# A change to a kernel

A Trainium2 kernel in raw Bass. Each change is traced through the code before it is run; then its result is given, and at the end why.

## The inputs

From the reference program:

~~~python
D_MODEL = 2048
BATCH = 1
SEQ = 256
DEPTH = 1
SB_HEADS = 4
SB_HEAD_DIM = 256
SB_WIDTH = SB_HEADS * SB_HEAD_DIM
Q_BLOCK = 128
K_BLOCK = 128
GM_GROUPS = 4
GM_CHUNK = 128
GM_WIDTH = 512
GM_GROUP_DIM = GM_WIDTH // GM_GROUPS
S5_WIDTH = 512
S5_GROUP_DIM = 16
S5_GROUPS = S5_WIDTH // S5_GROUP_DIM
S5_STATE = 64
S5_DT_MIN = 1e-3
S5_DT_MAX = 1e-1
N_BRANCH = 3
MEM_LEN = 256
X_HEADS = 4
X_HEAD_DIM = 128
X_WIDTH = X_HEADS * X_HEAD_DIM
FFN_HIDDEN = ((8 * D_MODEL + 3 * 256 - 1) // (3 * 256)) * 256
RMS_EPS = 1e-6
OFF_Q = SB_WIDTH
OFF_K = OFF_Q + SB_WIDTH
OFF_V = OFF_K + SB_WIDTH
OFF_GM = OFF_V + 2 * GM_WIDTH
OFF_S5 = OFF_GM + S5_WIDTH
N_IN = OFF_S5 + N_BRANCH * D_MODEL
kernel_name = "hybrid_sb_gmlp_s5_gated_block"
~~~

The reference program's inputs, by name, type and shape:

~~~text
x: float32 [1, 256, 2048]
mem: float32 [1, 256, 2048]
mix_pre_gain: float32 [1, 2048]
mix_post_gain: float32 [1, 2048]
w_in: float32 [1, 2048, 10752]
gm_v_gain: float32 [1, 512]
gm_w_s: float32 [1, 4, 128, 128]
gm_b_s: float32 [1, 4, 128]
s5_lam_re: float32 [1, 32, 64]
s5_lam_im: float32 [1, 32, 64]
s5_log_dt: float32 [1, 32]
s5_b_re: float32 [1, 32, 64, 16]
s5_b_im: float32 [1, 32, 64, 16]
s5_c_re: float32 [1, 32, 16, 64]
s5_c_im: float32 [1, 32, 16, 64]
s5_d: float32 [1, 512]
s5_w_glu: float32 [1, 512, 1024]
w_br_a: float32 [1, 1024, 2048]
w_br_b: float32 [1, 512, 2048]
w_br_c: float32 [1, 512, 2048]
w_out: float32 [1, 2048, 2048]
xattn_pre_gain: float32 [1, 2048]
xattn_post_gain: float32 [1, 2048]
mem_gain: float32 [1, 2048]
w_xq: float32 [1, 2048, 512]
w_xkv: float32 [1, 2048, 1024]
w_xo: float32 [1, 512, 2048]
ffn_pre_gain: float32 [1, 2048]
ffn_post_gain: float32 [1, 2048]
w_ffn_in: float32 [1, 2048, 11264]
w_ffn_out: float32 [1, 5632, 2048]
~~~

## The kernel

This version passes the check below. Parts that the changes do not touch are left out, as marked.

~~~python
from contextlib import ExitStack
import math
import concourse.bass as bass
from concourse import mybir
F32 = mybir.dt.float32
F32R = mybir.dt.float32r
BF16 = mybir.dt.bfloat16
ACT = mybir.ActivationFunctionType
ALU = mybir.AluOpType
AX = mybir.AxisListType
P = 128
HALVES = 2
SEQ = P * HALVES
D = 2048
NC = 512
KT = D // P
UK = 2
RING = 4
CU = KT // UK
# ... lines 20 to 24 left out
FFN = 5632
OFF_GATES = 3072 + 1024 + 512
OFF_S5 = 3072 + 1024
EPS = 1e-6
U_S5, U_PRE, U_PROJ, U_MID, U_GLU, U_GATE = 0, 8, 32, 96, 104, 108
U_BR, U_OUT, U_MK, U_XQ, U_MV = 172, 204, 236, 244, 252
U_XO, U_FI, U_FO, U_END = 260, 268, 444, 532
# ... lines 32 to 45 stand in the diff
TWO_PI = 2 * math.pi
PI_A = 6.28125
PI_B = 0.0019350051879882812
PI_C = TWO_PI - PI_A - PI_B
ROUND = 1.5 * 2 ** 23
PI_MAX = 3.1415925
class Chain:
    def __init__(self, engine, sem):
        self.engine, self.sem, self.count, self.offset = engine, sem, 0, 0
    def enter(self, reg, first, per):
        self.entered, self.per = self.count, per
        self.offset = (reg - first) * per if first else reg * per
    def leave(self, n):
        assert self.count - self.entered == self.per, (self.count - self.entered, self.per)
        self.count, self.offset = self.entered + n * self.per, 0
    def link(self, instruction):
        instruction.then_inc(self.sem, 1)
        self.count += 1
        self.engine.wait_ge(self.sem, self.offset + self.count)
def trunk(nc, units, x, x_t, mem, mem_t, columns, gm_ws_t, s5_b_t, s5_c_t, gm_v_gain,
          mix_post_gain, xattn_post_gain, ffn_post_gain, out):
    with ExitStack() as ctx:
        base = (nc.sbuf_base + 31) // 32 * 32
        KB = 1024
        def at(name, kb, shape, dt=F32):
            return nc.alloc_sbuf_tensor_at(name, [P] + shape, dt, offset=base + int(kb * KB))
        def ps(name, shape):
            return ctx.enter_context(nc.psum_tensor(name, shape, F32))
        def sem(name):
            return ctx.enter_context(nc.semaphore(name))
        raw = at("raw", 0, [RING, UK, NC])
        w_hi = at("w_hi", 16, [RING, UK, NC], F32R)
        w_lo = at("w_lo", 32, [RING, UK, NC], F32R)
        xT_hi = at("xT_hi", 48, [KT, SEQ], F32R)
        xT_lo = at("xT_lo", 64, [KT, SEQ], F32R)
# ... lines 81 to 156 left out
        hT_hi = at("hT_hi", 80, [FFN // P, SEQ], F32R)
        hT_lo = at("hT_lo", 124, [FFN // P, SEQ], F32R)
        silu_g = at("silu_g", 168, [HALVES, NC])
        hb = at("hb", 172, [HALVES, NC])
        hT_st = at("hT_st", 176, [HALVES, 4, 4, 32])
        h_blk = at("h_blk", 196, [HALVES, 4, 4, 32])
        xg = at("xg", 140, [HALVES, 4, 4, P])
# ... lines 164 to 169 stand in the diff
        ident = at("ident", 204.5, [P])
        lt = at("lt", 205, [P])
        gt = at("gt", 205.5, [P])
        le = at("le", 206, [P])
        ones = at("ones", 206.5, [P])
        cols = at("cols", 207, [P])
        ss = at("ss", 207.5, [4, HALVES, 4])
        inv = at("inv", 207.625, [8, HALVES])
# ... lines 178 to 181 left out
        acc = ps("acc", [P, HALVES, NC])
        side = ps("side", [P, 4, NC])
        tr = ps("tr", [P, 2, NC])
        def bank(b, h):
            return acc[:, h] if b == 0 else tr[:, h] if b == 3 else side[:, 2 * (b - 1) + h]
        w_landed = [sem(f"w_landed{i}") for i in range(RING)]
        hi_ready, lo_ready, unit_used = sem("hi_ready"), sem("lo_ready"), sem("unit_used")
        acc0_full = sem("acc0_full")
        acc_taken = [sem("acc0_taken"), sem("acc1_taken")]
        turned, turn_hi, turn_lo = sem("turned"), sem("turn_hi"), sem("turn_lo")
        inv_ready, rstd_ready = sem("inv_ready"), sem("rstd_ready")
# ... lines 193 to 218 left out
        mg_ready, xres_landed, gain_landed, mq_landed, m_raw_landed, mq_squared = (
            sem("mg_ready"), sem("xres_landed"), sem("gain_landed"), sem("mq_landed"), sem("m_raw_landed"),
            sem("mq_squared"))
        h_blocked = sem("h_blocked")
# ... lines 223 to 228 stand in the diff
        squared, x1_ready, x2_ready = sem("squared"), sem("x1_ready"), sem("x2_ready")
        k_turned, kx_ready, q_turned, qx_ready = sem("k_turned"), sem("kx_ready"), sem("q_turned"), sem("qx_ready")
        xz_done, xmax_ready, xexp_done, xp_ready, p_turned, pT_ready, xo_done, xo_hi, xo_lo = (
            sem("xz_done"), sem("xmax_ready"), sem("xexp_done"), sem("xp_ready"), sem("p_turned"),
            sem("pT_ready"), sem("xo_done"), sem("xo_hi"), sem("xo_lo"))
        y3_part, y3_std, out_ready, out_landed = sem("y3_part"), sem("y3_std"), sem("out_ready"), sem("out_landed")
        block = ctx.enter_context(nc.Block())
# ... lines 236 to 238 left out
        @block.sync
        def _(sp_):
            def load(u, slot):
                if not isinstance(u, int) or u >= RING:
                    sp_.wait_ge(lo_ready, u - (RING - 1))
                src = units[u] if isinstance(u, int) else units[bass.ds(u, 1)].rearrange("o p n -> (o p) n")
                sp_.dma_start(raw[:, slot].rearrange("p a b -> p (a b)"), src).then_inc(w_landed[slot], 16)
# ... lines 246 to 250 left out
            sp_.dma_start(x_raw[:, 1], x_t[0][:, SEQ:]).then_inc(xT_landed[0], 16)
            sp_.dma_start(raw[:, 0, 1], units[0][:, NC:]).then_inc(w_landed[0], 16)
            sp_.dma_start(x_raw[:, 2], x_t[1][:, 0:SEQ]).then_inc(xa_landed[1], 16)
            sp_.dma_start(raw[:, 1, 0], units[1][:, 0:NC]).then_inc(wa_landed[1], 16)
            sp_.dma_start(x_raw[:, 3], x_t[1][:, SEQ:]).then_inc(xT_landed[1], 16)
            sp_.dma_start(raw[:, 1, 1], units[1][:, NC:]).then_inc(w_landed[1], 16)
            for j in range(2, RING):
                load_x_turned(j)
                load(j, j)
            for j in range(RING, CU):
                load_x_turned(j)
                load(j, j % RING)
# ... lines 263 to 282 stand in the diff
            sp_.wait_ge(out_landed, 16 * len(OUT_PARTS))
        @block.gpsimd
        def _(pool):
# ... lines 286 to 368 left out
            g.dma_start(post_gain3[:], ffn_post_gain[0:1].to_broadcast([P, D])).then_inc(gain_landed, 16)
        @block.scalar
        def _(act):
# ... lines 372 to 375 left out
            def split(ub, qb, j):
                u = ub + j
                if isinstance(u, int) and u >= U_END:
                    return
                act.wait_ge(w_landed[j % RING], (qb + j // RING + 1) * 16)
# ... lines 381 to 412 stand in the diff
                else:
                    act.wait_ge(unit_used, u_last + 1)
            def take(g, u_last, dst, func, norm=None, b=0):
                for h in range(HALVES):
                    wait_acc(h, g, u_last)
                    src = bank(b, h)
                    d = dst(h)
                    if len(d.shape) == 3:
                        src = src.rearrange("p (b c) -> p b c", c=P)
                    a_.activation(d, src, func, scale=r_of(norm, h) if norm is not None else 1.0).then_inc(acc_taken[h], 1)
            def square(g, u_last, n, col, before, b=0):
                for h in range(HALVES):
                    wait_acc(h, g, u_last)
                    a_.activation(junk[:], bank(b, h), ACT.Square,
                                  accum_out=ss[:, n % 4, h, bass.ds(col, 1)]).then_inc(squared, 1)
                    act.wait_ge(squared, before + (h + 1))
# ... lines 429 to 444 left out
            def hidden_hi(i):
                act.wait_ge(hT_turned, i * 256)
                ks = bass.ds(i * 4 - 4, 4)
                a_.activation(hT_hi[:, ks].rearrange("p k (g c) -> p k g c", c=32),
                              hT_st[:].rearrange("p h b k c -> p k (h b) c"), ACT.Copy).then_inc(hT_hi_ready, 1)
# ... lines 450 to 708 left out
            act.wait_ge(rstd_ready, 6)
            def gate_half(i):
                for h in range(HALVES):
                    wait_acc(h, i * 2 + G_FI, i * 16 + (U_FI + 7))
                    a_.activation(silu_g[:, h], acc[:, h], ACT.Silu, scale=r_of(N_X2, h)).then_inc(acc_taken[h], 1)
            gate_half(0)
            for j in range(8, 16):
                if j == 9:
                    act.wait_ge(s_ready, 1)
                    a_.activation(S_hi[:].rearrange("p m q t -> p (m q t)"), S_f[:].rearrange("p m q t -> p (m q t)"),
                                  ACT.Copy).then_inc(s_hi, 1)
# ... lines 720 to 757 stand in the diff
        def _(dve):
            own = Chain(dve, dve_own)
            v_ = nc.vector
            def split(ub, j):
                u = ub + j
                if isinstance(u, int) and u >= U_END:
                    return
                s = j % RING
                dve.wait_ge(hi_ready, u + 1)
                v_.tensor_tensor(w_lo[:, s], raw[:, s], w_hi[:, s].bitcast(F32), ALU.subtract).then_inc(lo_ready, 1)
            def split_at(slot, v, hi=w_hi, lo=w_lo):
                dve.wait_ge(hi_ready, v + 1)
# ... lines 770 to 806 stand in the diff
                else:
                    dve.wait_ge(unit_used, u_last + 1)
            def turn_lo_parts(t, dst_hi, dst_lo, k0, gain=None, k0_gain=None):
                for b in range(2):
                    dve.wait_ge(turn_hi, t + b + 1)
                    if gain is None:
                        ks = bass.ds(k0 + 2 * b, 2)
                        last = v_.tensor_tensor(dst_lo[:, ks].rearrange("p k t -> p (k t)"), tr[:, b],
                                                dst_hi[:, ks].rearrange("p k t -> p (k t)").bitcast(F32), ALU.subtract)
                    else:
                        for k in range(2):
                            ks = bass.ds(k0 + (2 * b + k), 1)
                            last = v_.scalar_tensor_tensor(
# ... lines 820 to 823 left out
            def hidden_turn(i):
                if i == 1:
                    for h in range(HALVES):
                        dve.wait_ge(acc_taken[h], i * 2 + G_FI)
                else:
                    dve.wait_ge(hb_ready, i - 1)
                for h in range(HALVES):
                    last = v_.transpose(h_blk[:, h].rearrange("p a k c -> p k a c"),
                                        hb[:, h].rearrange("p (k a c) -> p k a c", k=4, a=4))
                last.then_inc(h_blocked, 1)
            def hidden_lo(i):
                dve.wait_ge(hT_hi_ready, i)
                ks = bass.ds(i * 4 - 4, 4)
                v_.tensor_tensor(hT_lo[:, ks].rearrange("p k (g c) -> p k g c", c=32),
                                 hT_st[:].rearrange("p h b k c -> p k (h b) c"),
                                 hT_hi[:, ks].rearrange("p k (g c) -> p k g c", c=32).bitcast(F32),
                                 ALU.subtract).then_inc(hT_ready, 1)
# ... lines 841 to 847 left out
            def gained(sq, dst, gain, col, b=0, norm=None):
                for h in range(HALVES):
                    dve.wait_ge(squared, sq + h)
                    if norm is not None and h == 1:
                        inverse(norm, D, 0)
                    v_.tensor_tensor(dst[:, h, bass.ds(col, NC)], bank(b, h), gain[:, bass.ds(col, NC)],
                                     ALU.mult).then_inc(acc_taken[h], 1)
# ... lines 855 to 1193 left out
            MX, NB, SUM, INV = range(4)
# ... lines 1195 to 1302 left out
            def x_sums_lo():
                dve.wait_ge(s_hi, 1)
                v_.tensor_tensor(S_lo[:].rearrange("p m q t -> p (m q t)"), S_f[:].rearrange("p m q t -> p (m q t)"),
                                 S_hi[:].rearrange("p m q t -> p (m q t)").bitcast(F32), ALU.subtract).then_inc(s_lo, 1)
            def product_first(h):
                wait_acc(h, G_FI + 1, U_FI + 15)
                dve.wait_ge(acc_taken[h], G_FI + 1)
                v_.scalar_tensor_tensor(hb[:, h], bank(1, h), rstd[:, N_X2, h:h + 1], silu_g[:, h],
                                        ALU.mult, ALU.mult).then_inc(acc_taken[h], 1)
            for j in range(8, 16):
                if j == 8:
# ... lines 1314 to 1332 stand in the diff
                for h in range(HALVES):
                    dve.wait_ge(acc_taken[h], i * 2 + (G_FI + 2))
# ... lines 1335 to 1400 stand in the diff
                    if half == h:
                        v_.scalar_tensor_tensor(xres[:, h, c0:c1], yg3[:, h, c0:c1], rstd[:, N_Y3, h:h + 1],
                                                xres[:, h, c0:c1], ALU.mult, ALU.add).then_inc(out_ready, 1)
        @block.tensor
        def _(pe):
            def chunk(ub, j0, g, units, hi, lo, side_step=None, first=True, last=True, k0=0, b=0, lag=1):
                for j in range(units):
                    s = (j0 + j) % RING
                    pe.wait_ge(lo_ready, ub + (j0 + j + 1))
                    for h in range(HALVES):
                        if first and j == 0 and lag:
                            pe.wait_ge(acc_taken[h], g + (1 - lag))
                        tok = slice(h * P, (h + 1) * P)
                        for k in range(UK):
                            kt = k0 + UK * j + k
                            begin, end = first and j == 0 and k == 0, last and j == units - 1 and k == UK - 1
# ... lines 1417 to 1636 left out
            for h in range(HALVES):
                pe.wait_ge(acc_taken[h], G_FI)
                for j in range(CU):
# ... lines 1640 to 1644 left out
                    mm = half_unit(0, h, xT_hi, xT_lo, UK * j, whi[:, j % RING], wlo[:, j % RING], j == 0, j == CU - 1)
                    if h == 1:
                        mm.then_inc(unit_used, 1)
                    elif j == CU - 1:
                        mm.then_inc(acc0_full, 1)
# ... lines 1650 to 1653 left out
            chunk(U_FI, CU, G_FI + 1, CU, xT_hi, xT_lo, b=1, lag=2)
            def pair_product(v, dst, hi, lo, begin, end):
                pe.wait_ge(lo_ready, v + 1)
                whi, wlo = w_hi[:, v % RING], w_lo[:, v % RING]
                for q in range(2):
                    pe.matmul(dst, hi(q), whi[:, q], start=(begin and q == 0), stop=False)
# ... lines 1660 to 1725 stand in the diff
    import concourse.bacc as _bacc
    from concourse import mybir as _mybir
    from concourse.bass_utils import run_bass_kernel_spmd as _run
    x = {name: _np.asarray(a) for name, a in inputs.items()}
    def column_chunk(w, col, k0=0, k1=None):
        part = w[0, k0 * P:None if k1 is None else k1 * P, col:col + NC]
        return part.reshape(-1, UK, P, NC).transpose(0, 2, 1, 3).reshape(-1, P, UK * NC)
    w_in = x["w_in"]
    gate = [column_chunk(w_in, OFF_GATES + c * NC) for c in range(12)]
    order = [column_chunk(w_in, OFF_S5), gate[8], gate[9], gate[10]]
    order += [column_chunk(w_in, c * NC) for c in range(8)]
    order += [gate[11]] + [column_chunk(x["s5_w_glu"], c * NC) for c in range(2)] + gate[:8]
    for i in range(4):
        order += [column_chunk(x[name], i * NC) for name in ("w_br_a", "w_br_b", "w_br_c")]
# ... lines 1740 to 1754 stand in the diff
        return a.reshape(-1, P).T
    def pair_column(a):
        return a.reshape(S5_PAIRS, 2 * STATE).T
# ... lines 1758 to 1764 left out
    for r, (b_part, c_part) in enumerate((("s5_b_re", "s5_c_re"), ("s5_b_im", "s5_c_im"))):
# ... lines 1766 to 1778 left out
    for name, a in laid.items():
        a = _np.ascontiguousarray(a)
        arrays[f"in_{name}"] = a
        args.append(nc.dram_tensor(f"in_{name}", a.shape, _mybir.dt.from_np(a.dtype), kind="ExternalInput").ap())
    args.append(nc.dram_tensor("out_0", (1, SEQ, D), F32, kind="ExternalOutput").ap())
# ... lines 1784 to 1786 left out
~~~

## The check

Each version is built for the chip and then run in the instruction-level simulator with its race detector on. The run must end, and the outputs must be finite and agree with the reference within bounds. A version can fail by a data race, a semaphore race, a deadlock, NaN or inf, wrong values, a read of memory that it has not written, or a refusal by the build. The simulator fills memory that was never written with NaN and refuses most reads of bytes that still belong to an earlier tile. The race detector takes semaphore waits and drains, with what follows from them, as order. Queue order serves between TensorE's matmuls and transposes, except in the row-tile case below; on another engine it does not order a compute instruction's write after an earlier compute instruction's read, whatever the distance. It also counts as data races, when nothing orders them, two engines on one PSUM bank and 32-partition quadrant, reads included; two matmuls from different row tiles of one tiling mode into one bank and quadrant; and two Pool instructions in which different Q7 cores both read or both write the same 16 partitions, the cores being counted from each operand's start partition. A wait on an engine's compute instruction covers its earlier compute instructions. Most reads of SBUF or PSUM bytes last written under another tensor's name are refused, padding included.

## Change 1, to the kernel above

~~~diff
--- before.py
+++ after.py
@@ -32,14 +32,51 @@
 G_S5, G_PRE, G_PROJ, G_MID, G_GLU, G_GATE, G_BR, G_OUT, G_MK, G_XQ, G_MV, G_XO, G_FI, G_FO = (
     0, 1, 4, 12, 13, 15, 23, 35, 39, 40, 41, 42, 46, 68)
 T_GLU, T_BR, T_X1 = 0, 2, 10
-FI_LOADS, FI_SPLITS, W_SPLITS = 16, 19, 7
-S_FI, S_FO, S_END = 284, 474, 562
-def pair_base(i):
+FI_SPLITS, FO_SPLITS, PAIRED = 19, 53, 3
+S_FI, S_FO, S_END = 284, 474, 580
+def late_units():
+    loads, steps = [], {}
+    free, rounds = [S_FI - 3 + k for k in range(RING)], [S_FI // RING] * RING
+    slot, pairs = 0, 0
+    def load():
+        nonlocal slot
+        s, slot = slot, (slot + 1) % RING
+        rounds[s] += 1
+        loads.append((S_FI + len(loads), s, free[s]))
+        return s, rounds[s] * 16
+    def plain(count):
+        for _ in range(count):
+            s, landed = load()
+            v = S_FI + len(steps)
+            steps[v] = ("plain", 0, 0, (s,), (landed,))
+            free[s] = v + 1
+    def pair():
+        nonlocal slot, pairs
+        v = S_FI + len(steps)
+        slots, landed = zip(*[load() for _ in range(4)])
+        for k in range(7):
+            steps[v + k] = ("pair", k, pairs, slots, landed)
+        for s, done in zip(slots, (7, 3, 5, 6)):
+            free[s] = v + done
+        slot, pairs = (slot + 1) % RING, pairs + 1
+    for _ in range(10):
+        plain(6)
+        pair()
+        plain(6)
+    for count in (12, 8, 4):
+        plain(count)
+        pair()
+    plain(8)
+    for count in (8, 8, 4):
+        plain(count)
+        pair()
+    plain(12)
+    assert len(steps) == S_END - S_FI
+    return loads, steps
+LATE_LOADS, LATE_STEPS = late_units()
+B11, B12, B22, B21 = range(4)
+def body_base(i):
     return S_FI + FI_SPLITS * (i - 1)
-def pair_slot(i, k):
-    return (k + i - 1) % RING
-def plain_slot(i, d):
-    return (d + i) % RING
 N_X, N_GM, N_Y1, N_MEM, N_X1, N_Y2, N_X2, N_Y3 = range(8)
 C_MIX, C_XAT, C_MEM, C_FFN, C_LRE, C_LIM, C_LDT, C_D, C_BS, C_END = 0, 16, 32, 48, 64, 80, 96, 112, 116, 120
 OUT_PARTS = ((0, 0, 1024), (0, 1024, 2048), (1, 0, 512), (1, 512, 1024), (1, 1024, 1536), (1, 1536, 2048))
@@ -164,6 +201,11 @@
         S_f = at("S_f", 156, [4, 2, P])
         S_hi = at("S_hi", 120, [4, 2, P], F32R)
         S_lo = at("S_lo", 164, [4, 2, P], F32R)
+        h_f = at("h_f", 48, [4, SEQ])
+        H_f = at("H_f", 52, [4, 2, P])
+        H_hi = [at(f"H_hi{k}", kb, [4, 2, P], F32R) for k, kb in enumerate((72, 168, 176))]
+        H_lo = [at(f"H_lo{k}", kb, [4, 2, P], F32R) for k, kb in enumerate((76, 172, 196))]
+        last_sum = at("last_sum", 168, [HALVES, NC])
         yg3 = at("yg3", 48, [HALVES, D])
         post_gain3 = at("post_gain3", 64, [D])
         junk = at("junk", 202.5, [NC])
@@ -223,6 +265,7 @@
         x2_scaled, s_ready, s_hi, s_lo = sem("x2_scaled"), sem("s_ready"), sem("s_hi"), sem("s_lo")
         t_ready, p1_copied, u_part, u_done, silu_ready, hb_ready = (
             sem("t_ready"), sem("p1_copied"), sem("u_part"), sem("u_done"), sem("silu_ready"), sem("hb_ready"))
+        hs_ready, hs_hi, hs_lo = sem("hs_ready"), sem("hs_hi"), sem("hs_lo")
         hT_turned, hT_hi_ready, hT_ready = sem("hT_turned"), sem("hT_hi_ready"), sem("hT_ready")
         y2_part, y2_std, x2_turned, x2_hi, x2_lo = (
             sem("y2_part"), sem("y2_std"), sem("x2_turned"), sem("x2_hi"), sem("x2_lo"))
@@ -263,20 +306,12 @@
             for j in range(CU, CU + 4):
                 load(j, j % RING)
                 load_x(j - CU)
-            with sp_.Fori(CU // RING + 1, (U_FI + FI_LOADS) // RING) as i:
+            with sp_.Fori(CU // RING + 1, S_FI // RING) as i:
                 for slot in range(RING):
                     load(i * RING + slot, slot)
-            def load_late(u, slot, splits):
+            for u, slot, splits in LATE_LOADS:
                 sp_.wait_ge(lo_ready, splits)
                 sp_.dma_start(raw[:, slot].rearrange("p a b -> p (a b)"), units[u]).then_inc(w_landed[slot], 16)
-            for i in range(1, 11):
-                u, v = U_FI + FI_LOADS * i, pair_base(i)
-                for k in range(4):
-                    load_late(u + k, pair_slot(i, k), v - 3 + k)
-                for d in range(12):
-                    load_late(u + 4 + d, plain_slot(i, d), v + (3, 5, 6, 7)[d] if d < 4 else v + d + 4)
-            for q in range(U_END - U_FO):
-                load_late(U_FO + q, (S_FO + q) % RING, S_FO + q - 3)
             for k, (h, c0, c1) in enumerate(OUT_PARTS):
                 sp_.wait_ge(out_ready, k + 1)
                 sp_.dma_start(out_v[:, h, c0:c1], xres[:, h, c0:c1]).then_inc(out_landed, 16)
@@ -381,32 +416,21 @@
                 if not isinstance(u, int) or u >= RING:
                     act.wait_ge(unit_used, u - (RING - 1))
                 a_.activation(w_hi[:, j % RING], raw[:, j % RING], ACT.Copy).then_inc(hi_ready, 1)
-            def split_at(slot, round_, v, dst=w_hi, need=None):
-                act.wait_ge(w_landed[slot], round_ * 16)
-                act.wait_ge(unit_used, v - (RING - 1) if need is None else need)
-                a_.activation(dst[:, v % RING], raw[:, slot], ACT.Copy).then_inc(hi_ready, 1)
             def split_first(j, need, dst=w_hi):
-                split_at(j % RING, U_FI // RING + j // RING + 1, U_FI + j, dst, need)
-            def split_out(q):
-                if q < U_END - U_FO:
-                    split_at((S_FO + q) % RING, U_FO // RING + q // RING + 1, S_FO + q)
-            def split_in(i, j):
-                if j >= FI_SPLITS:
-                    if i == 10:
-                        split_out(j - FI_SPLITS)
-                    else:
-                        split_in(i + 1, j - FI_SPLITS)
+                act.wait_ge(w_landed[j % RING], (U_FI // RING + j // RING + 1) * 16)
+                act.wait_ge(unit_used, need)
+                a_.activation(dst[:, j % RING], raw[:, j % RING], ACT.Copy).then_inc(hi_ready, 1)
+            def split_late(v):
+                if v >= S_END:
                     return
-                v, turn = pair_base(i) + j, (U_FI + FI_LOADS * i) // RING + 1
-                if j >= W_SPLITS:
-                    d = j - W_SPLITS
-                    split_at(plain_slot(i, d), turn + 1 + d // RING, v)
-                elif j in (0, 4, 5):
-                    split_at(pair_slot(i, {0: 0, 4: 2, 5: 3}[j]), turn, v)
+                kind, k, n, slots, landed = LATE_STEPS[v]
+                block = 0 if kind == "plain" else (B11, B11, B12, B11, B22, B21, B11)[k]
+                if kind == "plain" or k in (0, 4, 5):
+                    act.wait_ge(w_landed[slots[block]], landed[block])
                 else:
-                    act.wait_ge(t_ready, 4 * i - 4 + {1: 1, 2: 2, 3: 3, 6: 4}[j])
-                    act.wait_ge(unit_used, v - (RING - 1))
-                    a_.activation(w_hi[:, v % RING], raw[:, pair_slot(i, 1 if j == 2 else 0)], ACT.Copy).then_inc(hi_ready, 1)
+                    act.wait_ge(t_ready, 4 * n + {1: 1, 2: 2, 3: 3, 6: 4}[k])
+                act.wait_ge(unit_used, v - (RING - 1))
+                a_.activation(w_hi[:, v % RING], raw[:, slots[block]], ACT.Copy).then_inc(hi_ready, 1)
             def wait_acc(h, g, u_last):
                 if h == 0:
                     act.wait_ge(acc0_full, g + 1)
@@ -720,38 +744,56 @@
                 if j < 12:
                     split_first(j + RING, U_FI + j + 1)
                 else:
-                    split_in(1, j - 12)
+                    split_late(U_FI + j + RING)
             def ffn_in(i):
                 for j in range(FI_SPLITS):
-                    if j == 8:
-                        act.wait_ge(unit_used, pair_base(i) + 1)
+                    if j == 12:
+                        act.wait_ge(unit_used, body_base(i) + 7)
                         if i == 1:
                             act.wait_ge(acc_taken[1], G_FI + 2)
                         else:
                             act.wait_ge(hb_ready, i - 1)
                         a_.activation(silu_g[:, 0], side[:, 2], ACT.Copy).then_inc(p1_copied, 1)
-                    if j == 13:
+                    if j == 15:
+                        hidden_hi(i)
+                    if j == 17:
                         for h in range(HALVES):
                             act.wait_ge(acc_taken[h], i * 2 + (G_FI + 1))
                             a_.activation(silu_g[:, h], silu_g[:, h], ACT.Silu, scale=r_of(N_X2, h)).then_inc(silu_ready, 1)
-                    split_in(i, j + RING)
-                    if j == 14:
-                        hidden_hi(i)
+                    split_late(body_base(i) + j + RING)
             for i in range(1, 11):
                 ffn_in(i)
             preload(3, ACT.Sqrt)
-            for n in range(4):
-                for j in range(22 * n, 22 * n + 22):
-                    if j == 14:
-                        hidden_hi(11)
-                    if j == 22 * n + 21 and n < 3:
-                        square(G_FO + n, S_FO + j, N_Y3, n, 34 + 2 * n, n % 2)
-                    split_out(j + RING)
+            def y3_square(n, h, src):
+                act.wait_ge(acc_taken[h], G_FO + n + 1)
+                a_.activation(junk[:], src, ACT.Square, accum_out=ss[:, N_Y3 % 4, h, n:n + 1]).then_inc(squared, 1)
+                act.wait_ge(squared, 34 + 2 * n + h + 1)
+            for q in range(2 * FO_SPLITS):
+                pair, r = q // FO_SPLITS, q % FO_SPLITS
+                if q in (4, 7, 21):
+                    k = (4, 7, 21).index(q)
+                    if k == 1:
+                        act.wait_ge(h_blocked, 11)
+                    if k == 2:
+                        act.wait_ge(hT_ready, 11)
+                    act.wait_ge(hs_ready, k + 1)
+                    a_.activation(H_hi[k][:].rearrange("p m q t -> p (m q t)"), H_f[:].rearrange("p m q t -> p (m q t)"),
+                                  ACT.Copy).then_inc(hs_hi, 1)
+                if q == 15:
+                    hidden_hi(11)
+                if q in (45, 94):
+                    act.wait_ge(unit_used, S_FO + (39 if pair == 0 else 88))
+                    act.wait_ge(hs_ready, 3)
+                    act.wait_ge(hs_lo, 3)
+                    a_.activation(yg3[:, 0, 2 * pair * NC:(2 * pair + 1) * NC], side[:, 2], ACT.Copy).then_inc(p1_copied, 1)
+                if q in (51, 57, 102):
+                    n = {51: 0, 57: 1, 102: 2}[q]
+                    for h in range(HALVES):
+                        y3_square(n, h, yg3[:, h, n * NC:(n + 1) * NC])
+                split_late(S_FO + q + RING)
             act.wait_ge(y3_part, 1)
             for h in range(HALVES):
-                wait_acc(h, G_FO + 3, S_END - 1)
-                a_.activation(junk[:], bank(1, h), ACT.Square, accum_out=ss[:, N_Y3 % 4, h, 3:4]).then_inc(squared, 1)
-                act.wait_ge(squared, 41 + h)
+                y3_square(3, h, last_sum[:, h])
                 a_.activation(rstd[:, N_Y3, h:h + 1], ss[:, N_Y3 % 4, h, 3:4], ACT.Sqrt, scale=1.0 / D,
                               bias=inv[:, N_Y3, h:h + 1]).then_inc(y3_std, 1)
         @block.vector
@@ -770,37 +812,33 @@
                 v_.tensor_tensor(lo[:, v % RING], raw[:, slot], hi[:, v % RING].bitcast(F32), ALU.subtract).then_inc(lo_ready, 1)
             def split_first(j, hi=w_hi, lo=w_lo):
                 split_at(j % RING, U_FI + j, hi, lo)
-            def split_out(q):
-                if q < U_END - U_FO:
-                    split_at((S_FO + q) % RING, S_FO + q)
-            def split_in(i, j):
-                if j >= FI_SPLITS:
-                    if i == 10:
-                        split_out(j - FI_SPLITS)
-                    else:
-                        split_in(i + 1, j - FI_SPLITS)
+            def difference(dst, minuend, subtrahend):
+                v_.tensor_tensor(raw[:, dst], raw[:, minuend], raw[:, subtrahend], ALU.subtract).then_inc(t_ready, 1)
+            def split_late(v):
+                if v >= S_END:
                     return
-                turn = 16 * ((U_FI + FI_LOADS * i) // RING + 1)
-                b11, b12, b22, b21 = (pair_slot(i, k) for k in range(4))
-                def difference(n, dst, minuend, subtrahend):
-                    if n > 1:
-                        dve.wait_ge(t_ready, 4 * i - 5 + n)
-                    v_.tensor_tensor(raw[:, dst], raw[:, minuend], raw[:, subtrahend], ALU.subtract).then_inc(t_ready, 1)
-                if j == 1:
-                    dve.wait_ge(lo_ready, pair_base(i) + 1)
-                    dve.wait_ge(w_landed[b12], turn)
-                    difference(1, b11, b12, b11)
-                    dve.wait_ge(w_landed[b22], turn)
-                    difference(2, b12, b22, b12)
-                if j == 2:
-                    dve.wait_ge(lo_ready, pair_base(i) + 2)
-                    difference(3, b11, b22, b11)
-                if j == 5:
-                    dve.wait_ge(lo_ready, pair_base(i) + 4)
-                    dve.wait_ge(w_landed[b21], turn)
-                    difference(4, b11, b21, b11)
-                slot = plain_slot(i, j - W_SPLITS) if j >= W_SPLITS else (b11, b11, b12, b11, b22, b21, b11)[j]
-                split_at(slot, pair_base(i) + j)
+                kind, k, n, slots, landed = LATE_STEPS[v]
+                if kind == "plain":
+                    split_at(slots[0], v)
+                    return
+                b11, b12, b22, b21 = slots
+                if k == 1:
+                    dve.wait_ge(lo_ready, v)
+                    dve.wait_ge(w_landed[b12], landed[B12])
+                    difference(b11, b12, b11)
+                    dve.wait_ge(w_landed[b22], landed[B22])
+                    dve.wait_ge(t_ready, 4 * n + 1)
+                    difference(b12, b22, b12)
+                if k == 2:
+                    dve.wait_ge(lo_ready, v)
+                    dve.wait_ge(t_ready, 4 * n + 2)
+                    difference(b11, b22, b11)
+                if k == 5:
+                    dve.wait_ge(lo_ready, v - 1)
+                    dve.wait_ge(t_ready, 4 * n + 3)
+                    dve.wait_ge(w_landed[b21], landed[B21])
+                    difference(b11, b21, b11)
+                split_at((b11, b11, b12, b11, b22, b21, b11)[k], v)
             def wait_acc(h, g, u_last):
                 if h == 0:
                     dve.wait_ge(acc0_full, g + 1)
@@ -1314,19 +1352,15 @@
                     x_sums()
                 if j == 10:
                     x_sums_lo()
-                if j == 15:
-                    dve.wait_ge(rstd_ready, 6)
-                    product_first(0)
                 if j < 12:
                     split_first(j + RING)
                 else:
-                    split_in(1, j - 12)
+                    split_late(U_FI + j + RING)
             def up_sum(i, h):
                 if h == 0:
-                    dve.wait_ge(acc0_full, i * 2 + G_FI + 2)
+                    dve.wait_ge(acc0_full, G_FI + 2 + i)
                 else:
-                    dve.wait_ge(unit_used, pair_base(i + 1))
-                    dve.wait_ge(u_done, i)
+                    dve.wait_ge(unit_used, body_base(i + 1))
                 v_.tensor_tensor(hb[:, h], bank(1, h), hb[:, h], ALU.add).then_inc(acc_taken[h], 1)
             def hidden_product(i):
                 dve.wait_ge(silu_ready, 2 * i)
@@ -1335,66 +1369,118 @@
                     last = v_.scalar_tensor_tensor(hb[:, h], hb[:, h], rstd[:, N_X2, h:h + 1], silu_g[:, h], ALU.mult, ALU.mult)
                 last.then_inc(hb_ready, 1)
             def gate_sum(i, h):
-                if h == 0:
-                    dve.wait_ge(acc0_full, i * 2 + G_FI + 1)
-                else:
-                    dve.wait_ge(unit_used, pair_base(i) + 13)
+                dve.wait_ge(unit_used, body_base(i) + 12 + h)
+                if h == 1:
+                    dve.wait_ge(u_done, i)
                 v_.tensor_tensor(silu_g[:, h], acc[:, h], silu_g[:, h], ALU.add).then_inc(acc_taken[h], 1)
+            def sum_p6(m, first, second):
+                dve.wait_ge(p1_copied, m)
+                v_.tensor_tensor(second, tr[:, 1], first, ALU.add).then_inc(u_part, 1)
+            def sums_p7_p5(m, second, third):
+                dve.wait_ge(u_part, 3 * m - 2)
+                v_.tensor_tensor(third, tr[:, 0], second, ALU.add).then_inc(u_part, 1)
+                dve.wait_ge(u_part, 3 * m - 1)
+                v_.tensor_tensor(second, side[:, 3], second, ALU.add).then_inc(u_part, 1)
+            def sum_p5(m, third, fourth):
+                dve.wait_ge(u_part, 3 * m)
+                v_.tensor_tensor(fourth, side[:, 3], third, ALU.add).then_inc(u_done, 1)
             def ffn_in(i):
                 for j in range(FI_SPLITS):
-                    if j == 4:
+                    if j == 0:
                         if i == 1:
+                            dve.wait_ge(rstd_ready, 6)
+                            product_first(0)
                             product_first(1)
                         else:
+                            up_sum(i - 1, 0)
                             up_sum(i - 1, 1)
-                    if j == 5 and i > 1:
+                    if j == 1 and i > 1:
                         hidden_product(i - 1)
-                    if j == 6:
+                    if j == 2:
                         hidden_turn(i)
-                    if j == 9:
-                        dve.wait_ge(unit_used, pair_base(i) + 4)
+                    if j == 13:
+                        dve.wait_ge(unit_used, body_base(i) + 10)
                         dve.wait_ge(h_blocked, i)
-                        dve.wait_ge(p1_copied, i)
-                        v_.tensor_tensor(hb[:, 0], tr[:, 1], silu_g[:, 0], ALU.add).then_inc(u_part, 1)
-                    if j == 10:
-                        dve.wait_ge(u_part, 3 * i - 2)
-                        v_.tensor_tensor(silu_g[:, 1], tr[:, 0], hb[:, 0], ALU.add).then_inc(u_part, 1)
-                        dve.wait_ge(u_part, 3 * i - 1)
-                        v_.tensor_tensor(hb[:, 0], side[:, 3], hb[:, 0], ALU.add).then_inc(u_part, 1)
-                    if j == 11:
-                        dve.wait_ge(u_part, 3 * i)
-                        v_.tensor_tensor(hb[:, 1], side[:, 3], silu_g[:, 1], ALU.add).then_inc(u_done, 1)
-                    if j == 12:
+                        sum_p6(i, silu_g[:, 0], hb[:, 0])
+                    if j == 14:
+                        sums_p7_p5(i, hb[:, 0], silu_g[:, 1])
+                    if j == 15:
+                        sum_p5(i, silu_g[:, 1], hb[:, 1])
                         gate_sum(i, 0)
+                    if j == 16:
                         gate_sum(i, 1)
-                    if j == 18:
-                        up_sum(i, 0)
-                    split_in(i, j + RING)
-                    if j == 14:
+                    if j == 17:
                         hidden_lo(i)
+                    split_late(body_base(i) + j + RING)
             for i in range(1, 11):
                 ffn_in(i)
-            for n in range(4):
-                for j in range(22 * n, 22 * n + 22):
-                    if j == 0:
-                        up_sum(10, 1)
-                    if j == 1:
-                        hidden_product(10)
-                    if j == 2:
-                        hidden_turn(11)
-                    if j == 15:
-                        hidden_lo(11)
-                    if j == 22 * n + 21 and n < 3:
-                        if n == 0:
-                            dve.wait_ge(gain_landed, 48)
-                        gained(35 + 2 * n, yg3, post_gain3, n * NC, n % 2)
-                    if j == 70:
-                        own.link(v_.tensor_reduce(inv[:, N_Y3], ss[:, N_Y3 % 4, :, 0:3], AX.X, ALU.add))
-                        v_.tensor_scalar(inv[:, N_Y3], inv[:, N_Y3], 1.0 / D, EPS, ALU.mult, ALU.add).then_inc(y3_part, 1)
-                    split_out(j + RING)
+            def hidden_sums(k):
+                own.link(v_.tensor_tensor(h_f[:].rearrange("p k t -> p (k t)"),
+                                          hT_hi[:, 4 * k:4 * k + 4].rearrange("p k t -> p (k t)").bitcast(F32),
+                                          hT_lo[:, 4 * k:4 * k + 4].rearrange("p k t -> p (k t)").bitcast(F32), ALU.add))
+                v = h_f[:].rearrange("p (q e) (h t) -> p e h q t", e=2, h=2)
+                own.link(v_.tensor_tensor(H_f[:, 0], v[:, 0, 1], v[:, 1, 1], ALU.add))
+                own.link(v_.tensor_tensor(H_f[:, 1], H_f[:, 0], v[:, 0, 0], ALU.subtract))
+                v_.tensor_tensor(H_f[:, 2], v[:, 0, 0], v[:, 0, 1], ALU.subtract)
+                v_.tensor_tensor(H_f[:, 3], v[:, 1, 0], H_f[:, 1], ALU.subtract).then_inc(hs_ready, 1)
+            def hidden_sums_lo(k):
+                dve.wait_ge(hs_hi, k + 1)
+                v_.tensor_tensor(H_lo[k][:].rearrange("p m q t -> p (m q t)"), H_f[:].rearrange("p m q t -> p (m q t)"),
+                                 H_hi[k][:].rearrange("p m q t -> p (m q t)").bitcast(F32), ALU.subtract).then_inc(hs_lo, 1)
+            def y3_part_of(n, h):
+                return yg3[:, h, n * NC:(n + 1) * NC]
+            def y3_sum(n, h, ready):
+                dve.wait_ge(unit_used, ready)
+                v_.tensor_tensor(y3_part_of(n, h), bank(n % 2, h), y3_part_of(n, h), ALU.add).then_inc(acc_taken[h], 1)
+            def y3_gained(n):
+                dve.wait_ge(gain_landed, 48)
+                for h in range(HALVES):
+                    dve.wait_ge(squared, 34 + 2 * n + h + 1)
+                    v_.tensor_tensor(y3_part_of(n, h), y3_part_of(n, h), post_gain3[:, n * NC:(n + 1) * NC], ALU.mult)
+            for q in range(2 * FO_SPLITS):
+                pair = q // FO_SPLITS
+                n0, m = 2 * pair, 11 + pair
+                if q == 0:
+                    up_sum(10, 0)
+                    up_sum(10, 1)
+                if q == 1:
+                    hidden_product(10)
+                if q == 2:
+                    hidden_turn(11)
+                if q in (3, 5, 20):
+                    hidden_sums((3, 5, 20).index(q))
+                if q in (4, 7, 21):
+                    hidden_sums_lo((4, 7, 21).index(q))
+                if q == 19:
+                    hidden_lo(11)
+                if q in (46, 95):
+                    dve.wait_ge(unit_used, S_FO + (42 if pair == 0 else 91))
+                    sum_p6(m, y3_part_of(n0, 0), y3_part_of(n0 + 1, 0))
+                if q in (47, 96):
+                    sums_p7_p5(m, y3_part_of(n0 + 1, 0), y3_part_of(n0, 1))
+                if q in (48, 97):
+                    sum_p5(m, y3_part_of(n0, 1), y3_part_of(n0 + 1, 1))
+                if q in (49, 100):
+                    dve.wait_ge(u_done, m)
+                    for h in range(HALVES):
+                        y3_sum(n0, h, S_FO + q)
+                if q == 53:
+                    for h in range(HALVES):
+                        y3_sum(1, h, S_FO + q)
+                if q in (55, 72, 103):
+                    y3_gained({55: 0, 72: 1, 103: 2}[q])
+                if q == 104:
+                    own.link(v_.tensor_reduce(inv[:, N_Y3], ss[:, N_Y3 % 4, :, 0:3], AX.X, ALU.add))
+                    v_.tensor_scalar(inv[:, N_Y3], inv[:, N_Y3], 1.0 / D, EPS, ALU.mult, ALU.add).then_inc(y3_part, 1)
+                split_late(S_FO + q + RING)
             for h in range(HALVES):
-                dve.wait_ge(squared, 41 + h)
-                own.link(v_.tensor_tensor(yg3[:, h, 3 * NC:], bank(1, h), post_gain3[:, 3 * NC:], ALU.mult))
+                if h == 0:
+                    dve.wait_ge(acc0_full, G_FI + 14)
+                else:
+                    dve.wait_ge(unit_used, S_END)
+                v_.tensor_tensor(last_sum[:, h], bank(1, h), y3_part_of(3, h), ALU.add).then_inc(acc_taken[h], 1)
+                dve.wait_ge(acc_taken[h], G_FO + 4)
+                own.link(v_.tensor_tensor(yg3[:, h, 3 * NC:], last_sum[:, h], post_gain3[:, 3 * NC:], ALU.mult))
                 dve.wait_ge(y3_std, h + 1)
                 own.link(v_.reciprocal(rstd[:, N_Y3, h:h + 1], rstd[:, N_Y3, h:h + 1]))
                 for half, c0, c1 in OUT_PARTS:
@@ -1660,66 +1746,92 @@
                     pe.matmul(dst, hi(q), wlo[:, q], start=False, stop=False)
                     mm = pe.matmul(dst, lo(q), whi[:, q], start=False, stop=(end and q == 1))
                 mm.then_inc(unit_used, 1)
-            def x_block(e, h):
+            def block_of(hi, lo, g, e, h):
                 tok = slice(h * P, (h + 1) * P)
-                return (lambda q: xT_hi[:, 2 * q + e, tok]), (lambda q: xT_lo[:, 2 * q + e, tok])
-            def x_sum(m):
-                return (lambda q: S_hi[:, m, q]), (lambda q: S_lo[:, m, q])
-            def plain_units(v, b, kt0, first):
-                for j in range(6):
+                return (lambda q: hi[:, 4 * g + 2 * q + e, tok]), (lambda q: lo[:, 4 * g + 2 * q + e, tok])
+            def sum_of(hi, lo, m):
+                return (lambda q: hi[:, m, q]), (lambda q: lo[:, m, q])
+            def pair_products(v, hi, lo, g, s_hi_, s_lo_, x12_free, first, last):
+                pair_product(v, side[:, 2], *block_of(hi, lo, g, 0, 0), first, last)
+                pair_product(v + 1, side[:, 3], *sum_of(s_hi_, s_lo_, 0), first, last)
+                pair_product(v + 2, tr[:, 0], *sum_of(s_hi_, s_lo_, 2), first, last)
+                pair_product(v + 3, tr[:, 1], *sum_of(s_hi_, s_lo_, 1), first, last)
+                if x12_free is not None:
+                    pe.wait_ge(acc_taken[0], x12_free)
+                pair_product(v + 4, side[:, 0], *sum_of(s_hi_, s_lo_, 3), x12_free is not None, False)
+                pair_product(v + 5, acc[:, 0], *block_of(hi, lo, g, 1, 0), False, x12_free is not None)
+                pair_product(v + 6, acc[:, 1], *block_of(hi, lo, g, 1, 1), False, x12_free is not None)
+            def plain_units(v, count, b, hi, lo, kt0, begins=(None, None), last=False):
+                for j in range(count):
                     pe.wait_ge(lo_ready, v + j + 1)
                     whi, wlo = w_hi[:, (v + j) % RING], w_lo[:, (v + j) % RING]
                     for h in range(HALVES):
-                        if h == 1 and j == 0 and first is not None:
-                            pe.wait_ge(acc_taken[1], first)
+                        if j == 0 and begins[h] is not None:
+                            pe.wait_ge(acc_taken[h], begins[h])
                         tok = slice(h * P, (h + 1) * P)
                         for k in range(UK):
                             kt = kt0 + UK * j + k
-                            pe.matmul(bank(b, h), xT_hi[:, kt, tok], whi[:, k],
-                                      start=(h == 1 and j == 0 and k == 0 and first is not None), stop=False)
-                            pe.matmul(bank(b, h), xT_hi[:, kt, tok], wlo[:, k], start=False, stop=False)
-                            mm = pe.matmul(bank(b, h), xT_lo[:, kt, tok], whi[:, k], start=False, stop=(j == 5 and k == 1))
-                        if h == 0 and j == 5:
+                            pe.matmul(bank(b, h), hi[:, kt, tok], whi[:, k],
+                                      start=(j == 0 and k == 0 and begins[h] is not None), stop=False)
+                            pe.matmul(bank(b, h), hi[:, kt, tok], wlo[:, k], start=False, stop=False)
+                            mm = pe.matmul(bank(b, h), lo[:, kt, tok], whi[:, k], start=False,
+                                           stop=(last and j == count - 1 and k == 1))
+                        if h == 0 and last and b == 1 and j == count - 1:
                             mm.then_inc(acc0_full, 1)
                     mm.then_inc(unit_used, 1)
-            pe.wait_ge(s_lo, 1)
             for i in range(1, 11):
-                v = pair_base(i)
-                if i > 1:
+                v, taken = body_base(i), i * 2 + G_FI
+                plain_units(v, 6, 0, xT_hi, xT_lo, 4, (taken - 1, taken - 1))
+                if i == 1:
+                    pe.wait_ge(s_lo, 1)
+                else:
                     pe.wait_ge(u_done, i - 1)
-                pair_product(v, side[:, 2], *x_block(0, 0), True, True)
-                pair_product(v + 1, side[:, 3], *x_sum(0), True, True)
-                pair_product(v + 2, tr[:, 0], *x_sum(2), True, True)
-                pair_product(v + 3, tr[:, 1], *x_sum(1), True, True)
-                pe.wait_ge(acc_taken[0], i * 2 + G_FI)
-                pair_product(v + 4, side[:, 0], *x_sum(3), True, False)
-                pair_product(v + 5, acc[:, 0], *x_block(1, 0), True, False)
-                pe.wait_ge(acc_taken[1], i * 2 + (G_FI - 1))
-                pair_product(v + 6, acc[:, 1], *x_block(1, 1), True, False)
-                plain_units(v + W_SPLITS, 0, 4, None)
-                plain_units(v + W_SPLITS + 6, 1, 4, i * 2 + G_FI)
+                pair_products(v + 6, xT_hi, xT_lo, 0, S_hi, S_lo, taken, True, True)
+                plain_units(v + 13, 6, 1, xT_hi, xT_lo, 4, (None, taken), True)
+            def out_plain(q, count, n, g, begins=(None, None), last=False):
+                plain_units(S_FO + q, count, n, hT_hi, hT_lo, 4 * g, begins, last)
+            def out_pair(q, k, pair):
+                pe.wait_ge(hs_lo, k + 1)
+                pe.wait_ge(u_done, 10 + pair)
+                pair_products(S_FO + q, hT_hi, hT_lo, k, H_hi[k], H_lo[k], None, k == 0, k == PAIRED - 1)
             pe.wait_ge(hT_ready, 10)
-            for n in range(4):
-                units_in_order = 18 if n == 3 else 20
-                chunk(S_FO - 2, 22 * n + 2, G_FO + n, units_in_order, hT_hi, hT_lo, last=False, b=n % 2, lag=2)
-                if n == 0:
-                    pe.wait_ge(hT_ready, 11)
-                if n < 3:
-                    chunk(S_FO - 2, 22 * n + 22, G_FO + n, 2, hT_hi, hT_lo, first=False, k0=20 * UK, b=n % 2)
+            out_plain(0, 6, 0, 3, (G_FO - 1, G_FO - 1))
+            out_plain(6, 6, 1, 3, (G_FO, G_FO))
+            out_pair(12, 0, 0)
+            out_plain(19, 4, 0, 6)
+            out_plain(23, 4, 1, 6)
+            out_pair(27, 1, 0)
+            out_plain(34, 2, 0, 8)
+            out_plain(36, 2, 1, 8)
+            out_pair(38, 2, 0)
+            pe.wait_ge(hT_ready, 11)
+            out_plain(45, 4, 0, 9, last=True)
+            out_plain(49, 4, 1, 9, last=True)
+            out_plain(53, 4, 0, 3, (G_FO + 1, G_FO + 1))
+            out_plain(57, 4, 1, 3, (G_FO + 2, G_FO + 2))
+            out_pair(61, 0, 1)
+            out_plain(68, 4, 0, 5)
+            out_plain(72, 4, 1, 5)
+            out_pair(76, 1, 1)
+            out_plain(83, 2, 0, 7)
+            out_plain(85, 2, 1, 7)
+            out_pair(87, 2, 1)
+            out_plain(94, 6, 0, 8, last=True)
+            out_plain(100, 2, 1, 8)
             for h in range(HALVES):
                 tok = slice(h * P, (h + 1) * P)
-                for j in range(18, 22):
-                    s = (S_FO + 66 + j) % RING
+                for j in range(4):
+                    v = S_FO + 102 + j
                     if h == 0:
-                        pe.wait_ge(lo_ready, S_FO + 66 + j + 1)
+                        pe.wait_ge(lo_ready, v + 1)
                     for k in range(UK):
-                        kt = UK * j + k
-                        pe.matmul(bank(1, h), hT_hi[:, kt, tok], w_hi[:, s, k], start=False, stop=False)
-                        pe.matmul(bank(1, h), hT_hi[:, kt, tok], w_lo[:, s, k], start=False, stop=False)
-                        mm = pe.matmul(bank(1, h), hT_lo[:, kt, tok], w_hi[:, s, k], start=False, stop=(j == 21 and k == 1))
+                        kt = 36 + UK * j + k
+                        pe.matmul(bank(1, h), hT_hi[:, kt, tok], w_hi[:, v % RING, k], start=False, stop=False)
+                        pe.matmul(bank(1, h), hT_hi[:, kt, tok], w_lo[:, v % RING, k], start=False, stop=False)
+                        mm = pe.matmul(bank(1, h), hT_lo[:, kt, tok], w_hi[:, v % RING, k], start=False, stop=(j == 3 and k == 1))
                     if h == 1:
                         mm.then_inc(unit_used, 1)
-                    elif j == 21:
+                    elif j == 3:
                         mm.then_inc(acc0_full, 1)
 def kernel(**inputs):
     import numpy as _np
@@ -1740,15 +1852,19 @@
     order += [column_chunk(x["w_out"], i * NC) for i in range(4)]
     order += [column_chunk(x["w_xkv"], 0), column_chunk(x["w_xq"], 0), column_chunk(x["w_xkv"], NC)]
     order += [column_chunk(x["w_xo"], i * NC) for i in range(4)]
+    def blocks_of(left, right, g):
+        tiles = [[part[2 * g:2 * g + 2].reshape(2, P, UK, NC)[:, :, e].transpose(1, 0, 2).reshape(1, P, UK * NC) for e in range(2)]
+                 for part in (left, right)]
+        return [tiles[0][0], tiles[1][0], tiles[1][1], tiles[0][1]]
     for i in range(11):
-        pair = [column_chunk(x["w_ffn_in"], c + i * NC) for c in (0, FFN)]
-        if i:
-            blocks = [[part[0:2].reshape(2, P, UK, NC)[:, :, e].transpose(1, 0, 2).reshape(1, P, UK * NC) for e in range(2)]
-                      for part in pair]
-            order += [blocks[0][0], blocks[1][0], blocks[1][1], blocks[0][1], pair[0][2:], pair[1][2:]]
-        else:
-            order += pair
-    order += [column_chunk(x["w_ffn_out"], i * NC) for i in range(4)]
+        left, right = [column_chunk(x["w_ffn_in"], c + i * NC) for c in (0, FFN)]
+        order += [left[2:]] + blocks_of(left, right, 0) + [right[2:]] if i else [left, right]
+    for m, (plain, end) in enumerate((((3, 6, 6, 8, 8, 9), 9), ((3, 5, 5, 7, 7, 8), 8))):
+        left, right = [column_chunk(x["w_ffn_out"], (2 * m + c) * NC) for c in range(2)]
+        for g in range(3):
+            k0, k1 = 2 * plain[2 * g], 2 * plain[2 * g + 1]
+            order += [left[k0:k1], right[k0:k1]] + blocks_of(left, right, g)
+        order += [left[2 * end:], right[2 * end:]]
     def turned(a):
         return a[0].T.reshape(KT, P, SEQ).transpose(1, 0, 2)
     def column(a):
~~~

### Trace

1. Hunks in order.
- Constants: `late_units()` builds load and step tables; `S_END` becomes 580.
- Buffers: `h_f` 48, `H_f` 52, `H_hi` 72/168/176, `H_lo` 76/172/196, `last_sum` 168.
- Semaphores: `hs_ready`, `hs_hi`, `hs_lo`.
- SP: loads come from `LATE_LOADS`.
- ACT: `split_late`, moved P1 copy, silu and `hidden_hi`, three `H_hi` writes, `y3_square`.
- DVE: `split_late`, moved sums, `hidden_sums`, new y3 sums.
- PE: the body becomes plain 6, pair 7, plain 6; the output product gets three pairs per column pair.
- Host: weight order.

2. Do the tables add up? Body steps are 10*(6+7+6)=190, 284 to 474. Output steps are 12+7+8+7+4+7+8=53, then 8+7+8+7+4+7+12=53, ending at 580. Loads are 160 then 88, units 284 to 531. `rounds` starts at 71, so the first late load on slot 0 lands at 72*16, matching the 71 units per slot that `Fori(3, 71)` completes.

3. Can a load overwrite a live raw slot? The first pair starts at v=290. Its slots free at lo counts v+7, v+3, v+5, v+6. B11 is last used by k=6, B12 by k=2, B22 by k=4 and B21 by k=5. The difference reading B21 precedes the k=5 subtraction on DVE, so lo_ready v+6 covers it. The slot cursor then moves one place, giving waits v+3, v+5, v+6, v+7 in rising order. A pair's loads wait for v-3 to v, which need nothing later.

4. Are the in-place differences ordered? At k=1 `lo_ready, v` is base+1; at k=2 base+2; at k=5 `v - 1` is base+4, after k=3. The `t_ready` waits 4n+1, 4n+2, 4n+3 precede the dependent differences. ACT waits for 4n+1, 2, 3, 4 at k=1, 2, 3, 6. Pair numbers run 0 to 15 without a gap.

5. Algebra: T1=B12-B11, T3=B22-B12, T2=B22-T1, and the last is B21-T2. The view `v[:, e, h]` gives S1=A21+A22, S2=S1-A11, S3=A11-A21, and the fourth A12-S2. Products use sums 0, 2, 1, 3 against T1, T3, T2, B22. `sum_p6` makes P1+P6, then third adds P7, second adds P5, fourth is third+P5. These go to C12, C21 and C22; C11 takes P1. Both the FI buffers and the y3 parts follow that placement.

6. Does host order match PE order? For m=0, units 6-11 of each side, pair 0, 12-15, pair 1, 16-17, pair 2, 18-21. PE uses kt 12, 24, 32, 36. For m=1, units 6-9, 10-13, 14-15, 16-21; PE uses kt 12, 20, 28, 32, with bank 1 finishing from 36. `blocks_of` tile 4g+2q+e equals `block_of`.

7. acc_taken: after i=0 both are 48. Body 1 starts acc at 47, side[0] and side[1] at 48. Body 10 ends at 68, and its gate sum gives 67, the wait of `out_plain(0, ...)`; bank 1 waits 68. y3 sums give 69, 70, 71, 72. Steps 53 and 57 wait 69 and 70. acc0_full rises once per body: 49 after body 1, 58 after body 10, 59 after step 52, 60 in the tail. The waits are G_FI+2+i and G_FI+14=60.

8. Accumulation: body acc starts in the first plain run and stops in pair products; side[0] starts at k=4 and stops in the last plain run. Output banks start in their first plain run; side[2:4] and tr start only at pair 0 and stop at pair 2. No second start falls inside a bank's group.

9. Could the moved body sums deadlock or race? At j=12 ACT needs base+7, P1 at local step 6. At j=13 DVE needs base+10, P6 at step 9. Gate sums need base+12 and base+13. DVE has split through base+j+3 at each point, so all are reachable. ACT silu at j=17 follows DVE j=16. hb is free by h_blocked; silu_g[0] by hb_ready, or by acc_taken[1] for i=1. The removed u_done wait in `up_sum` is supplied by `gate_sum(i, 1)`. Next writes to side[2:4] and tr wait for u_done i-1.

10. New overlays. `h_f` and `H_f` take xT_hi bytes at q=3, after `up_sum(10, 1)` waited for unit_used 474. H_hi0 and H_lo0 occupy 72-80 KiB, above post_gain3's 64-72. H_hi1 takes silu_g and H_lo1 takes hb; ACT waits h_blocked 11, behind the final `hidden_product`. H_hi2 takes hT_st after hT_ready 11; H_lo2 takes h_blk, whose transfer was covered by hT_turned in `hidden_hi(11)`. The Pool lines issuing that transfer are left out.

11. May the second `hidden_sums` overwrite H_f while `hidden_sums_lo(0)` reads it? Its first write goes to h_f; `own.link` then waits on that instruction, covering the earlier DVE read. ACT's read was covered by hs_hi. The first h_f overwrite is ordered after H_f's construction by hs_ready followed by hs_hi. The reads of hT_lo belong to chunks completed many waits earlier.

12. ACT overwrites h_f bytes with yg3 at q=45. It waits for `hs_ready` 3 and `hs_lo` 3, and P1 is ready at S_FO+39. DVE then waits p1_copied 11 and S_FO+42. Meanwhile PE writes only side[0:2] and acc, so no bank conflict with side[2:4] or tr. The second pair phase waits u_done 11; its sums use 88 and 91, after steps 87 and 90.

13. Later y3 work: q=49 waits bank 0 through step 48, q=53 bank 1 through 52, q=100 bank 0 through 99. Squares at 51, 57, 102 raise squared to 36, 38, 40 before gains at 55, 72, 103. Reduction at 104 therefore sees columns 0-2. In-place gains follow ACT's reads. The q=104 link covers the last gain.

14. Tail: steps 102-105 occupy all four weight slots; splitting 105 needs unit_used 102 relative, already reached. last_sum overlays H_hi1 after step 82. The acc_taken wait separates `last_sum` from the in-place write to yg3, and ACT reads last_sum before making y3_std. DVE reads side[0] while PE writes side[1], separate banks.

15. New operand legality: ACT and DVE, both allowed on PSUM, use at most one PSUM input; H_hi/H_lo are produced as F32R under their own names. `slot` and `pairs` are nonlocal where changed.

16. No fault follows from the printed lines. The riskiest access is ACT's yg3 write over h_f at q=45, closed by `act.wait_ge(hs_ready, 3)`. The residual risk is a dependency in omitted Pool code or an untraced same-engine hazard. The forecast is a pass.

Verdict before the run: it passes the check (chance of passing: 83 in 100).

### Result

The version passed the check. It also gave the right result on a Trainium2 chip.

## Why change 1 passed

A near version failed with a data race:

~~~text
PsumBankConflict: PSUM bank conflict (core 0): DVE READ(side) and the earlier PE WRITE(side) both use PSUM bank 2, partitions 0-31, and nothing orders them: the earlier instruction is PE instruction #6558 and engine DVE is only synchronized with PE instructions through #6538.
Prior Instruction I-11756 :  PE Matmult out=[dt.float32@side_set:[[2048, 128], [1, 512]]] in=[dt.float32r@w_lo_51_set+3072:[[4096, 128], [1, 512]], dt.float32r@hT_hi_130_set+10752:[[11264, 128], [1, 128]]] start_tensor_calc=False stop_tensor_calc=False tile_size=(128, 128) tile_position=(0, 0) 
[cut]
~~~

From that version to this one:

~~~diff
--- before.py
+++ after.py
@@ -1476,5 +1476,5 @@
             for h in range(HALVES):
                 if h == 0:
-                    dve.wait_ge(acc0_full, G_FI + 13)
+                    dve.wait_ge(acc0_full, G_FI + 14)
                 else:
                     dve.wait_ge(unit_used, S_END)
~~~

The tightest place is the tail of the output product. PE finishes `bank(1, 0)`, that is `side[:, 0]`, then works on `side[:, 1]` while DVE already reads the first.

Only `acc0_full` separates them. It is 48 when the bodies begin. Ten bodies raise it to 58, `out_plain(49, 4, 1, 9, last=True)` to 59, and the tail's `elif j == 3:` branch to 60. Hence `dve.wait_ge(acc0_full, G_FI + 14)`, with `G_FI` 46, waits for the last h=0 matmul.

The near version waited for `G_FI + 13`, 59, already met by the first column pair. The message fits: bank 2 is `side[:, 0]`. The write reads `w_lo` at +3072 (slot 3, k=0) and `hT_hi` at +10752 (kt 42), so h=0, j=3, k=0, the 20th tail matmul. Counting 20 back from #6558 gives #6538, the end of step 101. That is what DVE inherits from the split of step 105, whose ACT half waits `unit_used` at v-3. The DVE read is likely the first `last_sum` addition.

The deciding rule is the checker's, shown in the message. The Trainium skill's PSUM page states the same hazard per bank and quadrant.

The trace in hindsight. The forecast was right. Step 7 decided it: "60 in the tail" and "G_FI+14=60" are the recounted values, the margin the near version missed by one. Step 14 used that order ("DVE reads side[0] while PE writes side[1]") without quoting the wait, and step 16 ranked the yg3 write over h_f as riskiest, so the near miss was covered but not singled out. Step 10 leaned on Pool lines that are left out, and step 16 kept that and same-engine hazards open; the pass settles both for the checker, and the correct chip run adds one result on hardware.

To carry over. When a change alters how often a shared counting semaphore rises, recount every increment up to each remaining wait, the last one above all: a threshold one too low is met by an earlier group's increment, and the PSUM read then overlaps matmuls into its bank.
